# Modulated input projection, gated linear attention and pooling, output projection, normalisation

A Trainium2 kernel in Tile, and a series of changes to it. Each change is traced through the code, then its result is given.

The kernel multiplies normalised, modulated tokens by w_in, whose pooling columns `fold_pool` first multiplies by pool_w, in two halves of 1024 tokens, each as a 2×2 block product made of seven products (`quad`), with every operand split into high and low F32R parts. `granule` builds the seven weight operands of a step in six `w` slots and saves them to wsd, from which `granule_again` reloads them in the second half; the first half's token operands fill 28 `s` slots. Each step's result goes through pooling or through chunked attention with a carried state, and is stored in mix. After the step loop, mix is multiplied by w_out, normalised, gated and added to x. Dependencies between instructions are tracked automatically, and each tag's slots pass on when all accesses to the earlier tile have finished.

## The inputs

The reference program's inputs, by name, type and shape:

~~~text
x: float32 [1, 2048, 1024]
c: float32 [1, 1024]
norm_pre_w: float32 [1, 1024]
ada_w: float32 [1, 1024, 3072]
ada_b: float32 [1, 3072]
w_in: float32 [1, 1024, 6144]
pool_w: float32 [1, 4, 256, 256]
pool_scale: float32 [1, 1024]
hgrn_lower_bounds: float32 [1, 1024]
hgrn_norm_w: float32 [1, 128]
w_out: float32 [1, 2048, 1024]
norm_post_w: float32 [1, 1024]
~~~

## The kernel

This version passes the check below.

~~~python
from contextlib import nullcontext
import numpy as np
import concourse.bacc as bacc
import concourse.bass as bass
from concourse import mybir
from concourse.bass_utils import run_bass_kernel_spmd
from concourse.masks import make_identity
from concourse.tile import TileContext
F32 = mybir.dt.float32
F32R = mybir.dt.float32r
BF16 = mybir.dt.bfloat16
U8 = mybir.dt.uint8
AF = mybir.ActivationFunctionType
ALU = mybir.AluOpType
PSUM = bass.MemoryType.PSUM
DRAM = bass.MemoryType.DRAM
P = 128
D = 1024
KB = D // P
KH = KB // 2
T = 2048
DEPTH = 1
HALF = 1024
BLK = 512
C = 128
NC_ = BLK // C
HEADS = 8
WINDOWS = (2, 4, 8, 16)
GW = 256
EPS = 1e-6
U0, G0, Q0, F0, V0, H0 = 0, 1024, 2048, 3072, 4096, 5120
MB = 16
L_ = 16
def view(ap, offset, dims):
    return bass.AP(tensor=ap.tensor, offset=ap.offset + offset, ap=[ap.ap[0]] + [list(d) for d in dims])
def build(nc, tc, a):
    w_in = a["w_in"][0].rearrange("(k p) n -> p k n", p=P)
    w_out = a["w_out"][0].rearrange("(k p) n -> p k n", p=P)
    ada_w = a["ada_w"][0].rearrange("(p j) n -> p j n", j=KB)
    x = a["x"][0]
    out = a["out"][0]
    with tc.tile_pool(name="dram", bufs=1, space=DRAM) as dram, \
            tc.tile_pool(name="const", bufs=1) as cp, \
            tc.tile_pool(name="big", bufs=1) as big, \
            tc.tile_pool(name="psum", bufs=1, space=PSUM) as pp:
        wup = dram.tile([D, D], F32, name="wup")
        mix = dram.tile([T // P, P, MB, P], F32, name="mix")
        hsd = dram.tile([8, P, KH, BLK], F32, name="hsd")
        gnrow = dram.tile([1, D], F32, name="gnrow")
        wsd = [dram.tile([7, P, 2, BLK], F32, name=f"wsd{i}") for i in range(3 * KB)]
        def s_tile(name, shape=(P, 2, BLK), dt=F32R):
            return big.tile(list(shape), dt, name=name, tag="s", bufs=28)
        def w_tile(name):
            return big.tile([P, 2, BLK], F32R, name=name, tag="w", bufs=6)
        def raw_tile(name, shape, dt=F32):
            return big.tile(shape, dt, name=name, tag="raw", bufs=1)
        def bank(tag, shape=(P, BLK)):
            bufs = {"mm": 3, "lv": 2, "o": 1, "kv": 1, "tp": 1}[tag]
            return pp.tile(list(shape), F32, name="ps_" + tag, tag="ps_" + tag, bufs=bufs)
        ident = cp.tile([P, P], F32, name="ident")
        make_identity(nc, ident)
        ones = cp.tile([P, P], F32, name="ones")
        nc.vector.memset(ones, 1.0)
        mhalf = cp.tile([P, 4], F32, name="mhalf")
        nc.vector.memset(mhalf, -0.5)
        rc = cp.tile([P, 4, 16], F32, name="rc")
        for g, w in enumerate(WINDOWS):
            for t in range(w - 1):
                nc.gpsimd.memset(rc[:, g, t:t + 1], float(np.float32(w) / np.float32(t + 1)))
        accs = []
        for i in range(2):
            t_ = cp.tile([P, NC_, C], F32, name=f"attn{i}")
            d_ = cp.tile([P, NC_, 32], F32, name=f"diag{i}")
            nc.gpsimd.memset(t_, 0.0)
            nc.gpsimd.memset(d_, 0.0)
            accs.append((t_, d_))
        state = [cp.tile([P, P], F32, name=f"state{h}") for h in range(HEADS)]
        halo = cp.tile([P, KB, L_], F32, name="halo")
        nc.gpsimd.memset(halo, 0.0)
        vec = cp.tile([P, 64], F32, name="vec")
        af = cp.tile([P, KB], F32, name="af")
        lb = cp.tile([P, KB], F32, name="lb")
        omlb = cp.tile([P, KB], F32, name="omlb")
        nomlb = cp.tile([P, KB], F32, name="nomlb")
        def rstd_of(ss, n, inv):
            nc.gpsimd.tensor_scalar(ss, ss, inv, EPS, ALU.mult, ALU.add)
            nc.gpsimd.tensor_tensor(ss, ss, mhalf[:, 0:n], ALU.pow)
        loads = []
        def load(dst, src):
            with tc.issue_after(loads[-1]) if loads else nullcontext():
                loads.append(nc.sync.dma_start(dst, src).ins)
        def modulate(eng, dst, src, k):
            if eng is nc.scalar:
                return nc.scalar.activation(dst, src, AF.Identity, scale=af[:, k:k + 1], bias=sh[:, k:k + 1])
            else:
                eng.tensor_scalar(dst, src, af[:, k:k + 1], sh[:, k:k + 1], ALU.mult, ALU.add)
        def part(hi, lo, raw):
            nc.scalar.copy(hi, raw)
            nc.vector.tensor_tensor(lo, raw, hi.bitcast(F32), ALU.subtract)
        wsp_cm = tc.tile_pool(name="wsp", bufs=1)
        wsp = wsp_cm.__enter__()
        ws_cm = tc.tile_pool(name="ws", bufs=1)
        ws = ws_cm.__enter__()
        def short(name, tag, bufs=1, n=BLK, pool=None):
            return (pool or wsp).tile([P, n], F32, name=name, tag=tag, bufs=bufs)
        masks = {0: cp.tile([P, 32], U8, name="mask0"), 1: cp.tile([P, 16], U8, name="mask1")}
        for q in range(4):
            qs = slice(q * 32, (q + 1) * 32)
            nc.vector.tensor_copy(masks[0][qs], ident[qs, qs])
            nc.vector.tensor_copy(masks[1][qs], ident[qs, qs].rearrange("p (n two) -> p n two", two=2)[:, :, 0])
        mt = wsp.tile([P, 64], F32, name="mt", tag="hx", bufs=2)
        for m in (2, 4, 8, 16):
            n = 64 // m
            mv = mt.rearrange("p (n m) -> p n m", m=m)
            nc.gpsimd.memset(mt, 1.0)
            nc.gpsimd.affine_select(out=mv, in_=mv, compare_op=ALU.is_ge, fill=0.0, base=0,
                                    pattern=[[-2 * m, n], [0, m]], channel_multiplier=1)
            nc.gpsimd.affine_select(out=mv, in_=mv, compare_op=ALU.is_ge, fill=0.0, base=m - 1,
                                    pattern=[[2 * m, n], [0, m]], channel_multiplier=-1)
            masks[m] = cp.tile([P, 16], U8, name=f"mask{m}")
            for q in range(4):
                qs = slice(q * 32, (q + 1) * 32)
                nc.vector.tensor_copy(masks[m][qs], mt[qs, q * 16:(q + 1) * 16])
        wup_v = wup.rearrange("(k p) n -> p k n", p=P)
        names = ("A11", "S1", "S2", "A12", "S3", "S4", "A22")
        S = {}
        stage = {(b, h): [s_tile("xn", dt=F32) for _ in range(2)] for b in range(2) for h in range(2)}
        stage[1, 1][1] = ws.tile([P, 2, BLK], F32, name="xn", tag="qk", bufs=4)
        def operand(raws):
            r = []
            for raw in raws:
                hi, lo = s_tile("hi"), s_tile("lo")
                for k in range(2):
                    part(hi[:, k], lo[:, k], raw[:, k])
                    r.append((hi[:, k], lo[:, k]))
            return r
        def fold_pool(g):
            raws = [s_tile("uraw", (P, 4, GW), F32) for _ in range(2)]
            for k4 in range(2):
                load(raws[k4], w_in[:, k4 * 4:k4 * 4 + 4, U0 + g * GW:U0 + (g + 1) * GW])
            pw = ws.tile([P, 2, GW], F32, name="pw", tag="f", bufs=2)
            load(pw, a["pool_w"][0, g].rearrange("(b p) n -> p b n", p=P))
            wo = [s_tile("wo", (P, 4, GW), F32) for _ in range(2)]
            for k4 in range(2):
                wuT = wsp.tile([P, 2, BLK], F32, name="wuT", tag="x1", bufs=1) if g == 3 else \
                    big.tile([P, 2, BLK], F32, name="wuT", tag="w", bufs=6)
                for b in range(2):
                    ps = bank("lv")
                    for k in range(4):
                        nc.tensor.transpose(ps[:, k * P:(k + 1) * P], raws[k4][:, k, b * P:(b + 1) * P], ident)
                    nc.scalar.copy(wuT[:, b], ps)
                for k2 in range(0, 4, 2):
                    ps = bank("mm", (P, 2, GW))
                    for k in range(2):
                        for b in range(2):
                            nc.tensor.matmul(ps[:, k], wuT[:, b, (k2 + k) * P:(k2 + k + 1) * P], pw[:, b],
                                             start=b == 0, stop=b == 1)
                    nc.scalar.copy(wo[k4][:, k2:k2 + 2], ps)
            def store():
                for k4 in range(2):
                    nc.sync.dma_start(wup_v[:, k4 * 4:k4 * 4 + 4, g * GW:(g + 1) * GW], wo[k4])
            return store
        ct = cp.tile([P, KB], F32, name="ct")
        load(ct, a["c"][0].rearrange("(p j) -> p j", j=KB))
        rows = wsp.tile([P, P], F32, name="rows", tag="w0", bufs=2)
        nc.vector.memset(rows, 0.0)
        nc.scalar.dma_start(rows[0:8], a["norm_pre_w"][0].rearrange("(k p) -> k p", p=P))
        nc.scalar.dma_start(rows[8:32], a["ada_b"][0].rearrange("(k p) -> k p", p=P))
        nc.scalar.dma_start(rows[32:40], a["hgrn_lower_bounds"][0].rearrange("(k p) -> k p", p=P))
        nc.scalar.dma_start(rows[40:48], a["pool_scale"][0].rearrange("(k p) -> k p", p=P))
        nc.scalar.dma_start(rows[48:49], a["hgrn_norm_w"])
        b0 = cp.tile([P, KB], F32, name="b0")
        mx = cp.tile([P, KB], F32, name="mx")
        sm = cp.tile([P, KB], F32, name="sm")
        vps = bank("tp", (P, P))
        nc.tensor.transpose(vps, rows, ident)
        nc.vector.tensor_copy(vec, vps[:, 0:64])
        nc.vector.tensor_copy(b0, vec[:, 32:40])
        nc.vector.tensor_copy(mx, b0)
        nc.vector.tensor_tensor(b0, b0, mx, ALU.subtract)
        nc.scalar.activation(b0, b0, AF.Exp)
        nc.vector.tensor_copy(sm, b0)
        nc.vector.reciprocal(sm, sm)
        nc.vector.tensor_tensor(sm, b0, sm, ALU.mult)
        nc.vector.tensor_tensor(lb, sm, sm, ALU.subtract)
        nc.vector.tensor_scalar(omlb, lb, -1.0, 1.0, ALU.mult, ALU.add)
        nc.vector.tensor_scalar(nomlb, lb, 1.0, -1.0, ALU.mult, ALU.add)
        sc = cp.tile([P, KB], F32, name="sc")
        nc.scalar.activation(sc, ct, AF.Sigmoid)
        nc.vector.tensor_tensor(sc, sc, ct, ALU.mult)
        acc = [ws.tile([P, D], F32, name="acc", tag="qk", bufs=4) for _ in range(2)]
        def ada_part(half, j0):
            for j in range(j0, j0 + 2):
                t_ = s_tile("ada", (P, D), F32)
                load(t_, ada_w[:, j, half * D:(half + 1) * D])
                with tc.high_priority():
                    if j == 0:
                        nc.vector.tensor_scalar(acc[half], t_, sc[:, 0:1], None, ALU.mult)
                    else:
                        nc.vector.scalar_tensor_tensor(acc[half], t_, sc[:, j:j + 1], acc[half], ALU.mult, ALU.add)
        def first_x(s):
            xt = [s_tile("xt", (P, D), F32) for _ in range(2)]
            for i in range(2):
                load(xt[i], x[s * 256 + i * P:s * 256 + (i + 1) * P])
            with tc.high_priority():
                ss = wsp.tile([P, 2], F32, name="ss", tag="ss", bufs=4)
                for i in range(2):
                    junk = wsp.tile([P, D], BF16, name="junk", tag="junk", bufs=1)
                    nc.scalar.activation(junk, xt[i], AF.Square, accum_out=ss[:, i:i + 1])
                rstd_of(ss, 2, 1.0 / D)
                for i in range(2):
                    nc.vector.tensor_scalar(xt[i], xt[i], ss[:, i:i + 1], None, ALU.mult)
                for k in range(0, KB, 2):
                    ps = bank("kv" if k % 4 else "tp", (P, 2, 2 * P))
                    for kk in range(2):
                        for i in range(2):
                            nc.tensor.transpose(ps[:, kk, i * P:(i + 1) * P], xt[i][:, (k + kk) * P:(k + kk + 1) * P], ident)
                    nc.scalar.copy(stage[s // 2, k // KH][k % KH // 2][:, :, s % 2 * 256:(s % 2 + 1) * 256], ps)
        folded = [fold_pool(0), fold_pool(1)]
        for j in range(0, KB, 2):
            ada_part(1, j)
        first_x(0)
        first_x(1)
        folded.append(fold_pool(2))
        for j in range(0, KB, 2):
            ada_part(0, j)
        mod = bank("o", (P, 2, KB))
        sh = cp.tile([P, KB], F32, name="sh")
        with tc.high_priority():
            for half in (1, 0):
                for k in range(KB):
                    nc.tensor.matmul(mod[:, half, k:k + 1], acc[half][:, k * P:(k + 1) * P], ones[:, 0:1],
                                     start=True, stop=True)
                if half:
                    nc.vector.tensor_tensor(af, mod[:, 1], vec[:, 16:24], ALU.add)
                    nc.vector.scalar_tensor_tensor(af, af, 1.0, vec[:, 0:8], ALU.add, ALU.mult)
                else:
                    nc.vector.tensor_tensor(sh, mod[:, 0], vec[:, 8:16], ALU.add)
        def granule(no, parts, ld=nc.sync.dma_start, begin=None):
            raw = raw_tile("wraw", [P, KB, 2 * P])
            for i, (src, c0) in enumerate(parts):
                ld(raw[:, :, i * P:(i + 1) * P], src[:, :, c0:c0 + P])
            B11, B12 = raw[:, 0:KH, 0:P], raw[:, 0:KH, P:]
            B21, B22 = raw[:, KH:, 0:P], raw[:, KH:, P:]
            def put(src, i):
                w = w_tile("w")
                wv = w.rearrange("p s (k n) -> p s k n", n=P)
                part(wv[:, 0], wv[:, 1], src)
                if begin:
                    folded.append(lambda: nc.sync.dma_start(wsd[no][i], w.bitcast(F32)))
                else:
                    nc.sync.dma_start(wsd[no][i], w.bitcast(F32))
                return wv
            r = {}
            r[0] = put(B11, 0)
            if begin:
                r[3] = put(B21, 3)
            nc.gpsimd.tensor_tensor(B11, B12, B11, ALU.subtract)
            r[1] = put(B11, 1)
            nc.gpsimd.tensor_tensor(B12, B22, B12, ALU.subtract)
            nc.gpsimd.tensor_tensor(B11, B22, B11, ALU.subtract)
            r[2] = put(B11, 2)
            if not begin:
                r[3] = put(B21, 3)
            r[4] = put(B12, 4)
            r[5] = put(B22, 5)
            nc.gpsimd.tensor_tensor(B21, B21, B11, ALU.subtract)
            with tc.issue_after(begin) if begin else nullcontext():
                r[6] = put(B21, 6)
            return r
        def granule_again(no):
            pair = raw_tile("wpair", [P, 2, 2, BLK], F32R)
            nc.sync.dma_start(pair.bitcast(F32), wsd[no][0:2].rearrange("o p s n -> p o s n"))
            r = [pair[:, 0], pair[:, 1]]
            for i in range(2, 7):
                w = w_tile("w")
                nc.sync.dma_start(w.bitcast(F32), wsd[no][i])
                r.append(w)
            return [w.rearrange("p s (k n) -> p s k n", n=P) for w in r]
        def product(ps, w, s, start):
            for k in range(KH):
                for a_, b_ in ((0, 0), (0, 1), (1, 0)):
                    nc.tensor.matmul(ps, w[:, a_, k], s[k][b_], start=start and k == a_ == b_ == 0,
                                     stop=k == KH - 1 and a_ == 1, skip_group_check=not start)
        def quad(W, c12, c21, c22, begin=None):
            X, Z, Y = bank("mm"), bank("mm"), bank("mm")
            product(X, W[0], S["A11"], True)
            with tc.high_priority():
                nc.scalar.copy(c21, X)
            if begin:
                product(X, W[3], S["A12"], False)
                begin()
            product(Z, W[1], S["S1"], True)
            with tc.high_priority():
                nc.scalar.copy(c22, Z)
                nc.gpsimd.tensor_tensor(c22, c22, c21, ALU.add)
            product(Y, W[2], S["S2"], True)
            with tc.high_priority():
                nc.vector.tensor_tensor(c12, Y, c21, ALU.add)
            if not begin:
                product(X, W[3], S["A12"], False)
            product(Y, W[4], S["S3"], False)
            with tc.high_priority():
                nc.vector.tensor_tensor(c22, Y, c22, ALU.add)
            product(Z, W[5], S["S4"], False)
            with tc.high_priority():
                nc.vector.tensor_tensor(c12, Z, c12, ALU.add)
            product(Y, W[6], S["A22"], False)
            with tc.high_priority():
                nc.vector.tensor_tensor(c21, Y, c21, ALU.add)
            return X
        def first_block():
            for n in ("A11", "A12"):
                S[n] = []
                for j in range(2):
                    hi, lo = s_tile("hi"), s_tile("lo")
                    for k in range(2):
                        kb = (n == "A12") * KH + 2 * j + k
                        t_ = stage[0, kb // KH][j][:, k]
                        last = modulate(nc.scalar, hi[:, k], t_, kb)
                        modulate(nc.gpsimd if k else nc.vector, t_, t_, kb)
                        nc.vector.tensor_tensor(lo[:, k], t_, hi[:, k].bitcast(F32), ALU.subtract)
                        S[n].append((hi[:, k], lo[:, k]))
            return last.ins
        def first_sums():
            A11, A12, A21, A22 = stage[0, 0], stage[0, 1], stage[1, 0], stage[1, 1]
            S1 = [s_tile("s1", dt=F32) for _ in range(2)]
            for j in range(2):
                for k in range(2):
                    for h, t_ in ((0, A21[j][:, k]), (1, A22[j][:, k])):
                        modulate(nc.scalar if h == 0 else nc.gpsimd if k else nc.vector, t_, t_, h * KH + 2 * j + k)
                    nc.vector.tensor_tensor(S1[j][:, k], A21[j][:, k], A22[j][:, k], ALU.add)
                    nc.gpsimd.tensor_tensor(A21[j][:, k], A11[j][:, k], A21[j][:, k], ALU.subtract)
                    nc.vector.tensor_tensor(A11[j][:, k], S1[j][:, k], A11[j][:, k], ALU.subtract)
            S["S1"] = operand(S1)
            S["S2"] = operand(A11)
            for j in range(2):
                for k in range(2):
                    nc.gpsimd.tensor_tensor(A12[j][:, k], A12[j][:, k], A11[j][:, k], ALU.subtract)
            S["S3"] = operand(A21)
            S["S4"] = operand(A12)
            S["A22"] = operand(A22)
        def second_sums(i):
            n = P // 2
            xt = wsp.tile([P, D], F32, name="x1", tag="x1", bufs=1)
            for b in range(2):
                t = HALF + b * BLK + i * n
                nc.sync.dma_start(xt[b * n:(b + 1) * n], x[t:t + n])
            ss = wsp.tile([P, 1], F32, name="ss1", tag="ss1", bufs=2)
            junk = wsp.tile([P, D], BF16, name="junk", tag="junk", bufs=1)
            nc.scalar.activation(junk, xt, AF.Square, accum_out=ss)
            rstd_of(ss, 1, 1.0 / D)
            nc.vector.tensor_scalar(xt, xt, ss, None, ALU.mult)
            for k4 in range(0, KH, 2):
                ps = bank("tp", (P, 2, 2, P))
                for k in range(2):
                    for j in range(2):
                        kk = k4 + k + j * KH
                        nc.tensor.transpose(ps[:, k, j], xt[:, kk * P:(kk + 1) * P], ident)
                for k in range(2):
                    hc = short("hc", "hc", n=2 * P).rearrange("p (j t) -> p j t", t=n)
                    hs = short("hs", "hs", n=2 * P).rearrange("p (j t) -> p j t", t=n)
                    for j in range(2):
                        to = hc[:, 2 * j:2 * j + 2].rearrange("p b t -> p (b t)")
                        modulate(nc.scalar, to, ps[:, k, j], k4 + k + j * KH)
                    A11, A21, A12, A22 = (hc[:, j] for j in range(4))
                    S1, S2, S3, S4 = (hs[:, j] for j in range(4))
                    nc.gpsimd.tensor_tensor(S1, A21, A22, ALU.add)
                    nc.gpsimd.tensor_tensor(S2, S1, A11, ALU.subtract)
                    nc.gpsimd.tensor_tensor(S3, A11, A21, ALU.subtract)
                    nc.gpsimd.tensor_tensor(S4, A12, S2, ALU.subtract)
                    for j, t_ in ((0, hc), (4, hs)):
                        nc.sync.dma_start(hsd[j:j + 4, :, k4 + k, i * n:(i + 1) * n].rearrange("j p t -> p j t"), t_)
        def load_sums():
            of = {"A11": 0, "A12": 2, "A22": 3, "S1": 4, "S2": 5, "S3": 6, "S4": 7}
            for n in names:
                raws = [s_tile("sum", dt=F32), ws.tile([P, 2, BLK], F32, name="sum", tag="qk", bufs=4) if n == names[-1] else s_tile("sum", dt=F32)]
                for j, raw in enumerate(raws):
                    nc.sync.dma_start(raw, hsd[of[n], :, 2 * j:2 * j + 2])
                S[n] = operand(raws)
        def gate_row():
            gn = wsp.tile([P, D], F32, name="gn", tag="x1", bufs=1)
            for j in range(KB):
                for n in range(2):
                    ns = slice(n * BLK, (n + 1) * BLK)
                    t_ = short("adag", "junk")
                    nc.sync.dma_start(t_, ada_w[:, j, 2 * D + n * BLK:2 * D + (n + 1) * BLK])
                    if j == 0:
                        nc.vector.tensor_scalar(gn[:, ns], t_, sc[:, 0:1], None, ALU.mult)
                    else:
                        nc.vector.scalar_tensor_tensor(gn[:, ns], t_, sc[:, j:j + 1], gn[:, ns], ALU.mult, ALU.add)
            for n in range(4):
                ns = slice(n * 2 * P, (n + 1) * 2 * P)
                b_, w_ = (short("rowb", tag, n=2 * P)[0:1] for tag in ("hc", "hs"))
                nc.sync.dma_start(b_, a["ada_b"][:, 2 * D + n * 2 * P:2 * D + (n + 1) * 2 * P])
                nc.sync.dma_start(w_, a["norm_post_w"][:, ns])
                ps = bank("lv", (P, 2 * P))
                nc.tensor.matmul(ps, ones, gn[:, ns], start=True, stop=True)
                nc.vector.tensor_tensor(b_, ps[0:1], b_, ALU.add)
                nc.vector.tensor_tensor(b_, b_, w_, ALU.mult)
                nc.sync.dma_start(gnrow[:, ns], b_)
        def store_mix(kb, t0, src):
            j = t0 // P
            nc.sync.dma_start(mix[j:j + NC_, :, kb].rearrange("j p t -> p j t"), src.rearrange("p (j t) -> p j t", t=P))
        def pool_block(kb, t0, ue, last_ue, gate, pre):
            g = kb // 2
            win = WINDOWS[g]
            L = win - 1
            sg = short("sg", "og", 3)
            with tc.high_priority():
                nc.scalar.activation(sg, gate, AF.Sigmoid)
                nc.vector.tensor_tensor(sg, gate, sg, ALU.mult)
            nc.gpsimd.tensor_copy(ue[:, 0:L_], last_ue)
            s_ = short("s_", "w0", 2, n=L_ + BLK)
            nc.vector.tensor_tensor(s_[:, 2:], ue[:, 2:], ue[:, 1:-1], ALU.add)
            d = 2
            while d < win:
                s2 = short("s2", "wh", n=L_ + BLK)
                lo_ = 2 * d
                nc.vector.tensor_tensor(s2[:, lo_:], s_[:, lo_:], s_[:, lo_ - d:-d], ALU.add)
                s_, d = s2, 2 * d
                if d < win:
                    s3 = short("s3", "w0", 2, n=L_ + BLK)
                    lo_ = 2 * d
                    nc.vector.tensor_tensor(s3[:, lo_:], s_[:, lo_:], s_[:, lo_ - d:-d], ALU.add)
                    s_, d = s3, 2 * d
            if t0 == 0:
                nc.vector.tensor_tensor(s_[:, L_:L_ + L], s_[:, L_:L_ + L], rc[:, g, 0:L], ALU.mult)
            dd = s_[:, L_:]
            nc.vector.scalar_tensor_tensor(dd, dd, 1.0 / win, ue[:, L_:], ALU.mult, ALU.subtract)
            nc.vector.tensor_tensor(sg, sg, dd, ALU.mult)
            store_mix(kb, t0, sg)
        def pool_step(kb, base, W):
            ue = [short("ue", "vc", 2, L_ + BLK) for _ in range(2)]
            gx = short("gx", "hx", 2)
            X = quad(W, ue[0][:, L_:], gx, ue[1][:, L_:])
            pool_block(kb, base, ue[0], halo[:, kb], X, None)
            pool_block(kb, base + BLK, ue[1], ue[0][:, BLK:], gx, None)
            nc.gpsimd.tensor_copy(halo[:, kb], ue[1][:, BLK:])
        def fq_step(hd, W, begin=None):
            qk = [ws.tile([P, 2, BLK], F32, name="qk", tag="qk", bufs=4) for _ in range(2)]
            fs = [short("f", "f", 2, pool=ws) for _ in range(2)]
            X = quad(W, qk[0][:, 0], fs[1], qk[1][:, 0], begin)
            nc.scalar.activation(fs[0], X, AF.Sigmoid)
            nc.scalar.activation(fs[1], fs[1], AF.Sigmoid)
            r = []
            for b in range(2):
                f, Q, K = fs[b], qk[b][:, 0], qk[b][:, 1]
                nc.scalar.activation(K, f, AF.Identity, scale=nomlb[:, hd:hd + 1], bias=omlb[:, hd:hd + 1])
                nc.scalar.activation(f, f, AF.Identity, scale=omlb[:, hd:hd + 1], bias=lb[:, hd:hd + 1])
                tcn = short("tcn", "tcn", 2, pool=ws)
                td = ws.tile([P, NC_], F32, name="td", tag="td", bufs=4)
                tm = {1: f}
                o, src, n = 0, f, BLK
                while n > NC_:
                    sv = src.rearrange("p (n two) -> p n two", two=2)
                    n //= 2
                    dst = tcn[:, o:o + n] if n > NC_ else td
                    nc.gpsimd.tensor_tensor(dst, sv[:, :, 0], sv[:, :, 1], ALU.mult)
                    tm[BLK // n] = dst
                    src, o = dst, o + n
                r.append((qk[b], tm))
            return r
        def attn_unit(hd, b, qk, tm):
            attn, diag = accs[b]
            Q, K = qk[:, 0], qk[:, 1]
            f = tm[1]
            def sums(w, m):
                n = 32 >> m
                ps = bank("lv", (P, NC_ * n))
                for q in range(4):
                    nc.tensor.matmul(ps[q * 32:(q + 1) * 32], ones[:, 0:32], view(w, q * n, [(4 * n, NC_), (1, n)]),
                                     start=True, stop=True)
                dst = diag if m == 0 else view(diag[:, 0, :], 1, [(32, NC_), (2, n)])
                mk = view(masks[m][:, :], 0, [(0, NC_), (1, n)])
                nc.vector.copy_predicated(dst, mk, ps.rearrange("p (c t) -> p c t", t=n))
            w0 = short("w0", "w0", 2)
            nc.vector.tensor_tensor(w0, Q, K, ALU.mult)
            sums(w0, 0)
            nc.vector.tensor_tensor(Q, Q, f, ALU.mult)
            Qp, Kp = (t_.rearrange("p (n two) -> p n two", two=2) for t_ in (Q, K))
            w1 = short("w1", "w0", 2, n=BLK // 2)
            nc.gpsimd.tensor_tensor(w1, Qp[:, :, 1], Kp[:, :, 0], ALU.mult)
            sums(w1, 1)
            def place(m, data):
                n = 16 // m
                dst = view(diag[:, 0, :], m, [(32, NC_), (2 * m, n), (1, m)])
                mk = view(masks[m][:, :], 0, [(0, NC_), (m, n), (1, m)])
                nc.vector.copy_predicated(dst, mk, view(data, 0, [(16, NC_), (m, n), (1, m)]))
            def update(m):
                n = BLK // (2 * m)
                tv = tm[m]
                if m == 1:
                    dst = view(Q, 1, [(BLK - 1, 2), (2, n)])
                    t_ = view(tv[:, 0:1], 0, [(1, 2), (2, n)])
                else:
                    dst = view(Q, m, [(BLK - m, 2), (2 * m, n), (1, m)])
                    t_ = view(tv[:, 0:1], 0, [(1, 2), (2, n), (0, m)])
                nc.vector.tensor_tensor(dst, dst, t_, ALU.mult)
            update(1)
            for m in (2, 4, 8, 16):
                ps = bank("lv", (P, NC_ * 16))
                for c in range(NC_):
                    for q in range(4):
                        t = c * C + q * 32
                        nc.tensor.matmul(ps[q * 32:(q + 1) * 32, c * 16:(c + 1) * 16], K[:, t:t + 32],
                                         view(Q, t + m, [(2 * m, 16 // m), (1, m)]), start=True, stop=True)
                place(m, ps)
                update(m)
            for q in range(4):
                qs = slice(q * 32, (q + 1) * 32)
                nc.scalar.copy(attn[qs, :, qs], diag[qs])
            ps = bank("lv", (P, NC_, 32))
            for c in range(NC_):
                for q in (0, 2):
                    t = c * C + q * 32
                    nc.tensor.matmul(ps[q * 32:(q + 1) * 32, c], K[:, t:t + 32], Q[:, t + 32:t + 64],
                                     start=True, stop=True)
            for q in (0, 2):
                eng = nc.vector.tensor_copy if q else nc.scalar.copy
                qs = slice(q * 32, (q + 1) * 32)
                eng(attn[qs, :, (q + 1) * 32:(q + 2) * 32], ps[qs])
            update(32)
            ps = bank("lv", (P, NC_, 64))
            for c in range(NC_):
                t = c * C
                nc.tensor.matmul(ps[0:64, c], K[:, t:t + 64], Q[:, t + 64:t + 128], start=True, stop=True)
            nc.scalar.copy(attn[0:64, :, 64:128], ps[0:64])
            update(64)
            return attn, qk, tm[C]
        def hv_step(W):
            vc = [short("vc", "vc", 2, L_ + BLK) for _ in range(2)]
            gx = short("gx", "hx", 2)
            X = quad(W, vc[0][:, 0:BLK], gx, vc[1][:, 0:BLK])
            r = []
            for b in range(2):
                pre = gx if b else X
                g = short("g", "g", 2, pool=ws)
                nc.scalar.activation(g, pre, AF.Sigmoid)
                nc.vector.tensor_tensor(g, pre, g, ALU.mult)
                ps = bank("tp", (P, NC_, P))
                for c in range(NC_):
                    nc.tensor.transpose(ps[:, c], vc[b][:, c * C:(c + 1) * C], ident)
                v = ws.tile([P, NC_, P], F32, name="v", tag="v", bufs=2)
                nc.scalar.copy(v, ps)
                r.append((v, g))
            return r
        def out_unit(hd, t0, attn, qk, td, v, g):
            first = t0 == 0
            Q, K = qk[:, 0], qk[:, 1]
            ps = bank("tp", (P, NC_, P))
            for c in range(NC_):
                nc.tensor.transpose(ps[:, c], K[:, c * C:(c + 1) * C], ident)
            kd = ws.tile([P, NC_, P], F32, name="kd", tag="kd", bufs=1)
            nc.scalar.copy(kd, ps)
            kv = bank("kv", (P, NC_, P))
            for c in range(NC_):
                nc.tensor.matmul(kv[:, c], kd[:, c], v[:, c], start=True, stop=True)
            sx = ws.tile([P, NC_ - 1, P], F32, name="sx", tag="sx", bufs=1)
            st = state[hd]
            ops = bank("o", (P, NC_, P))
            for c in range(NC_):
                s_in = st if c == 0 else sx[:, c - 1]
                s_out = st if c == NC_ - 1 else sx[:, c]
                zero = first and c == 0
                nc.tensor.matmul(ops[:, c], attn[:, c], v[:, c], start=True, stop=zero)
                if not zero:
                    nc.tensor.matmul(ops[:, c], Q[:, c * C:(c + 1) * C], s_in, start=False, stop=True)
                    nc.vector.scalar_tensor_tensor(s_out, s_in, td[:, c:c + 1], kv[:, c], ALU.mult, ALU.add)
                else:
                    nc.vector.tensor_copy(s_out, kv[:, c])
            og = short("og", "og", 3).rearrange("p (c v) -> p c v", v=P)
            ss = ws.tile([P, NC_], F32, name="ss", tag="ss", bufs=4)
            for c in range(NC_):
                nc.scalar.activation(og[:, c], ops[:, c], AF.Square, accum_out=ss[:, c:c + 1])
            rstd_of(ss, NC_, 1.0 / P)
            nc.vector.tensor_tensor(og, ops, view(ss, 0, [(1, NC_), (0, P)]), ALU.mult)
            ps = bank("tp", (P, NC_, P))
            for c in range(NC_):
                nc.tensor.transpose(ps[:, c], og[:, c], ident)
            nc.vector.tensor_tensor(g, ps.rearrange("p c t -> p (c t)"), g, ALU.mult)
            store_mix(KB + hd, t0, g)
        w_res = {}
        def load_w_out(i):
            raws = raw_tile("woraw", [P, 2, D]) if i % 2 == 0 else None
            for j in range(2):
                k = 2 * i + j
                raw = raws[:, j] if raws else big.tile([P, D], F32, name="woraw", tag="w", bufs=6)
                nc.sync.dma_start(raw, w_out[:, k])
                s = vec[:, 40 + k:41 + k] if k < KB else vec[:, 48:49]
                for n in range(2):
                    ns = slice(n * BLK, (n + 1) * BLK)
                    w = s_tile("wout") if i < 7 else w_tile("wout")
                    nc.scalar.activation(w[:, 0], raw[:, ns], AF.Copy, scale=s)
                    nc.vector.scalar_tensor_tensor(w[:, 1], raw[:, ns], s, w[:, 0].bitcast(F32), ALU.mult, ALU.subtract)
                    w_res[k, n] = w[:, 0], w[:, 1]
        fin = []
        mixes = []
        gnb = []
        def load_mix(t):
            hi = fin[0].tile([P, MB, P], F32R, name="mix_hi", tag="hi", bufs=2)
            lo = fin[0].tile([P, MB, P], F32R, name="mix_lo", tag="lo", bufs=1)
            for k in range(0, MB, 8):
                mp = fin[0].tile([P, 8, P], F32, name="mp", tag="mp", bufs=1)
                nc.sync.dma_start(mp, mix[t][:, k:k + 8])
                part(hi[:, k:k + 8], lo[:, k:k + 8], mp)
            return hi, lo
        steps = []
        for half in range(2):
            for hd in range(HEADS):
                steps.append((half, "fq", hd))
                if half == 0 and hd >= 1:
                    steps.append((half, "pool", hd - 1))
                if half == 0 and hd == HEADS - 1:
                    steps.append((half, "pool", hd))
                steps.append((half, "hv", hd))
                if half == 1 and hd >= 2:
                    steps.append((half, "pool", hd - 2))
            steps += [] if half == 0 else [(half, "pool", KB - 2), (half, "pool", KB - 1)]
        def columns(step):
            half, what, n = step
            if what == "fq":
                return (w_in, F0 + n * P), (w_in, Q0 + n * P)
            if what == "hv":
                return (w_in, H0 + n * P), (w_in, V0 + n * P)
            return (w_in, G0 + n * P), (wup_v, n * P)
        def weights(step, ld=nc.sync.dma_start, begin=None):
            no = ("fq", "hv", "pool").index(step[1]) * KB + step[2]
            return granule_again(no) if step[0] else granule(no, columns(step), ld, begin)
        with tc.high_priority():
            begun = first_block()
        W = weights(steps[0], load, begun)
        def second_block():
            first_x(2)
            first_x(3)
            folded.append(fold_pool(3))
            with tc.issue_after(loads[-1]):
                for store in folded:
                    store()
            first_sums()
        pending = []
        for i, step in enumerate(steps):
            half, what, n = step
            base = half * HALF
            if i and steps[i - 1][0] != half:
                load_sums()
            nxt = weights(steps[i + 1]) if 0 < i < len(steps) - 1 else None
            if what == "fq":
                fq = fq_step(n, W, None if i else second_block)
                nxt = nxt or weights(steps[1])
                pending = [attn_unit(n, b, *fq[b]) for b in range(2)]
            elif what == "hv":
                vg = hv_step(W)
                for b in range(2):
                    out_unit(n, base + b * BLK, *pending[b], *vg[b])
            else:
                pool_step(n, base, W)
            if half == 0 and what == "hv" and n < HEADS - 2:
                second_sums(n)
            if half == 0 and what == "pool" and n in (2, 4):
                second_sums(HEADS - 4 + n // 2 + 1)
            if half == 1 and what == "hv" and n == 3:
                gate_row()
            W = nxt
            if half == 1 and what == "hv" and n == HEADS - 1:
                ws_cm.__exit__(None, None, None)
                fin_cm = tc.tile_pool(name="fin", bufs=1)
                fin.append(fin_cm.__enter__())
        mixes.append(load_mix(0))
        for i in range(MB // 2):
            load_w_out(i)
        mixes.append(load_mix(1))
        gn = w_tile("gnb").bitcast(F32).rearrange("p s n -> p (s n)")
        nc.sync.dma_start(gn, gnrow[0].partition_broadcast(P))
        for t in range(T // P):
            ts = slice(t * P, (t + 1) * P)
            final = t == T // P - 1
            xt = wsp.tile([P, D], F32, name="xf", tag="x1", bufs=1)
            nc.sync.dma_start(xt, x[ts])
            hi, lo = mixes.pop(0)
            yb = [bank("mm"), bank("lv")]
            todo = [(k, a_, s, n) for k in range(MB) for a_, s in ((hi, 0), (hi, 1), (lo, 0)) for n in range(2)]
            if final:
                todo.sort(key=lambda q_: q_[3])
            for k, a_, s, n in todo:
                nc.tensor.matmul(yb[n], a_[:, k], w_res[k, n][s],
                                 start=k == 0 and a_ is hi and s == 0, stop=k == MB - 1 and a_ is lo)
            if t + 2 < T // P:
                mixes.append(load_mix(t + 2))
            ss = wsp.tile([P, 2], F32, name="ssy", tag="ss", bufs=4)
            ot = raw_tile("ot", [P, D]) if t % 2 else big.tile([P, D], F32, name="ot", tag="w", bufs=6)
            for n in range(2):
                ns = slice(n * BLK, (n + 1) * BLK)
                nc.scalar.activation(ot[:, ns], yb[n], AF.Square, accum_out=ss[:, n:n + 1])
            nc.vector.tensor_tensor(ss[:, 0:1], ss[:, 0:1], ss[:, 1:2], ALU.add)
            rstd_of(ss[:, 0:1], 1, 1.0 / D)
            for n in range(2):
                ns = slice(n * BLK, (n + 1) * BLK)
                nc.vector.scalar_tensor_tensor(ot[:, ns], yb[n], ss[:, 0:1], gn[:, ns], ALU.mult, ALU.mult)
                nc.vector.tensor_tensor(ot[:, ns], ot[:, ns], xt[:, ns], ALU.add)
                if final:
                    nc.sync.dma_start(out[ts, ns], ot[:, ns])
            if not final:
                nc.sync.dma_start(out[ts], ot)
        fin_cm.__exit__(None, None, None)
        wsp_cm.__exit__(None, None, None)
def kernel(x, c, norm_pre_w, ada_w, ada_b, w_in, pool_w, pool_scale,
           hgrn_lower_bounds, hgrn_norm_w, w_out, norm_post_w):
    arrays = dict(x=x, c=c, norm_pre_w=norm_pre_w, ada_w=ada_w, ada_b=ada_b, w_in=w_in, pool_w=pool_w,
                  pool_scale=pool_scale, hgrn_lower_bounds=hgrn_lower_bounds, hgrn_norm_w=hgrn_norm_w,
                  w_out=w_out, norm_post_w=norm_post_w)
    arrays = {k: np.ascontiguousarray(np.asarray(v)) for k, v in arrays.items()}
    nc = bacc.Bacc("TRN2", target_bir_lowering=False, num_devices=1, dynamic_dma_scratch_size=1024)
    a = {k: nc.dram_tensor(k, v.shape, mybir.dt.from_np(v.dtype), kind="ExternalInput").ap()
         for k, v in arrays.items()}
    a["out"] = nc.dram_tensor("out_0_dram", arrays["x"].shape, F32, kind="ExternalOutput").ap()
    with TileContext(nc, schedule_with_timeline_sim=True) as tc:
        build(nc, tc, a)
    r = run_bass_kernel_spmd(nc, [arrays], core_ids=[0])
    return r.results[0]["out_0_dram"]
~~~

## The check

Each version is built for the chip and then run in the instruction-level simulator with its race detector on. The run must end, and the outputs must be finite and agree with the reference within bounds. A version can fail by a data race (a PSUM bank conflict among them), a semaphore race, a deadlock, NaN or inf, wrong values, a read of memory that it has not written, or a refusal by the build. The simulator fills memory that was never written with NaN and refuses most reads of bytes that still belong to an earlier tile. Tile gives a tile its slot at its first write; tiles of one tag take their slots in the order in which the code first writes them, while other ready work may be reordered; a deadlock over slots is found when the kernel is built.

## Change 1, to the kernel above

~~~diff
--- before.py
+++ after.py
@@ -91,7 +91,7 @@
                 loads.append(nc.sync.dma_start(dst, src).ins)
         def modulate(eng, dst, src, k):
             if eng is nc.scalar:
-                return nc.scalar.activation(dst, src, AF.Identity, scale=af[:, k:k + 1], bias=sh[:, k:k + 1])
+                nc.scalar.activation(dst, src, AF.Identity, scale=af[:, k:k + 1], bias=sh[:, k:k + 1])
             else:
                 eng.tensor_scalar(dst, src, af[:, k:k + 1], sh[:, k:k + 1], ALU.mult, ALU.add)
         def part(hi, lo, raw):
@@ -142,8 +142,7 @@
             load(pw, a["pool_w"][0, g].rearrange("(b p) n -> p b n", p=P))
             wo = [s_tile("wo", (P, 4, GW), F32) for _ in range(2)]
             for k4 in range(2):
-                wuT = wsp.tile([P, 2, BLK], F32, name="wuT", tag="x1", bufs=1) if g == 3 else \
-                    big.tile([P, 2, BLK], F32, name="wuT", tag="w", bufs=6)
+                wuT = big.tile([P, 2, BLK], F32, name="wuT", tag="w", bufs=6)
                 for b in range(2):
                     ps = bank("lv")
                     for k in range(4):
@@ -236,7 +235,7 @@
                     nc.vector.scalar_tensor_tensor(af, af, 1.0, vec[:, 0:8], ALU.add, ALU.mult)
                 else:
                     nc.vector.tensor_tensor(sh, mod[:, 0], vec[:, 8:16], ALU.add)
-        def granule(no, parts, ld=nc.sync.dma_start, begin=None):
+        def granule(no, parts, ld=nc.sync.dma_start, begin=False):
             raw = raw_tile("wraw", [P, KB, 2 * P])
             for i, (src, c0) in enumerate(parts):
                 ld(raw[:, :, i * P:(i + 1) * P], src[:, :, c0:c0 + P])
@@ -246,10 +245,7 @@
                 w = w_tile("w")
                 wv = w.rearrange("p s (k n) -> p s k n", n=P)
                 part(wv[:, 0], wv[:, 1], src)
-                if begin:
-                    folded.append(lambda: nc.sync.dma_start(wsd[no][i], w.bitcast(F32)))
-                else:
-                    nc.sync.dma_start(wsd[no][i], w.bitcast(F32))
+                nc.sync.dma_start(wsd[no][i], w.bitcast(F32))
                 return wv
             r = {}
             r[0] = put(B11, 0)
@@ -265,8 +261,7 @@
             r[4] = put(B12, 4)
             r[5] = put(B22, 5)
             nc.gpsimd.tensor_tensor(B21, B21, B11, ALU.subtract)
-            with tc.issue_after(begin) if begin else nullcontext():
-                r[6] = put(B21, 6)
+            r[6] = put(B21, 6)
             return r
         def granule_again(no):
             pair = raw_tile("wpair", [P, 2, 2, BLK], F32R)
@@ -282,14 +277,14 @@
                 for a_, b_ in ((0, 0), (0, 1), (1, 0)):
                     nc.tensor.matmul(ps, w[:, a_, k], s[k][b_], start=start and k == a_ == b_ == 0,
                                      stop=k == KH - 1 and a_ == 1, skip_group_check=not start)
-        def quad(W, c12, c21, c22, begin=None):
+        def quad(W, c12, c21, c22, begin=False):
             X, Z, Y = bank("mm"), bank("mm"), bank("mm")
             product(X, W[0], S["A11"], True)
             with tc.high_priority():
                 nc.scalar.copy(c21, X)
             if begin:
                 product(X, W[3], S["A12"], False)
-                begin()
+                first_sums()
             product(Z, W[1], S["S1"], True)
             with tc.high_priority():
                 nc.scalar.copy(c22, Z)
@@ -317,11 +312,10 @@
                     for k in range(2):
                         kb = (n == "A12") * KH + 2 * j + k
                         t_ = stage[0, kb // KH][j][:, k]
-                        last = modulate(nc.scalar, hi[:, k], t_, kb)
+                        modulate(nc.scalar, hi[:, k], t_, kb)
                         modulate(nc.gpsimd if k else nc.vector, t_, t_, kb)
                         nc.vector.tensor_tensor(lo[:, k], t_, hi[:, k].bitcast(F32), ALU.subtract)
                         S[n].append((hi[:, k], lo[:, k]))
-            return last.ins
         def first_sums():
             A11, A12, A21, A22 = stage[0, 0], stage[0, 1], stage[1, 0], stage[1, 1]
             S1 = [s_tile("s1", dt=F32) for _ in range(2)]
@@ -437,7 +431,7 @@
             pool_block(kb, base, ue[0], halo[:, kb], X, None)
             pool_block(kb, base + BLK, ue[1], ue[0][:, BLK:], gx, None)
             nc.gpsimd.tensor_copy(halo[:, kb], ue[1][:, BLK:])
-        def fq_step(hd, W, begin=None):
+        def fq_step(hd, W, begin=False):
             qk = [ws.tile([P, 2, BLK], F32, name="qk", tag="qk", bufs=4) for _ in range(2)]
             fs = [short("f", "f", 2, pool=ws) for _ in range(2)]
             X = quad(W, qk[0][:, 0], fs[1], qk[1][:, 0], begin)
@@ -624,30 +618,27 @@
             if what == "hv":
                 return (w_in, H0 + n * P), (w_in, V0 + n * P)
             return (w_in, G0 + n * P), (wup_v, n * P)
-        def weights(step, ld=nc.sync.dma_start, begin=None):
+        def weights(step, ld=nc.sync.dma_start, begin=False):
             no = ("fq", "hv", "pool").index(step[1]) * KB + step[2]
             return granule_again(no) if step[0] else granule(no, columns(step), ld, begin)
+        W = weights(steps[0], load, True)
         with tc.high_priority():
-            begun = first_block()
-        W = weights(steps[0], load, begun)
-        def second_block():
-            first_x(2)
-            first_x(3)
-            folded.append(fold_pool(3))
-            with tc.issue_after(loads[-1]):
-                for store in folded:
-                    store()
-            first_sums()
+            first_block()
+        first_x(2)
+        first_x(3)
+        folded.append(fold_pool(3))
+        with tc.issue_after(loads[-1]):
+            for store in folded:
+                store()
         pending = []
         for i, step in enumerate(steps):
             half, what, n = step
             base = half * HALF
             if i and steps[i - 1][0] != half:
                 load_sums()
-            nxt = weights(steps[i + 1]) if 0 < i < len(steps) - 1 else None
+            nxt = weights(steps[i + 1]) if i + 1 < len(steps) else None
             if what == "fq":
-                fq = fq_step(n, W, None if i else second_block)
-                nxt = nxt or weights(steps[1])
+                fq = fq_step(n, W, i == 0)
                 pending = [attn_unit(n, b, *fq[b]) for b in range(2)]
             elif what == "hv":
                 vg = hv_step(W)
~~~

The change calls weights before first_block, moves first_x(2), first_x(3), fold_pool(3) and the stores ahead of the step loop, and takes every wuT from tag `w`. Two things are to be checked: whether fold_pool(3)'s wuT, following r[6] in tag `w`, gets a slot without waiting for work behind its own `mm` banks, and whether every wsd and wup store precedes the reads of its data.

Tag `w` has 6 slots. After the six wuT tiles of folds 0 to 2, its first writes are r[0], r[3], r[1], r[2], r[4], r[5], then r[6], then fold_pool(3)'s wuT. In tag `ps_mm`, fold_pool(3) now runs before the step loop, so its four banks `bank("mm", (P, 2, GW))` come ahead of X.

The first six operands fill `w`, so r[6]'s copy in `part` waits for one of them. The earliest to be read is r[0], in `product(X, W[0], S["A11"], True)`. X waits behind fold_pool(3)'s banks. The matmuls that write those banks read wuT, and `nc.scalar.copy(wuT[:, b], ps)` waits for a `w` slot behind r[6]. The circle is closed: both `lv` banks keep transposes that cannot be copied out, and the first `wraw` stays held because r[6] has not read B21.

The stores are in order: `put` writes wsd, which only `granule_again` reads in the second half, and the wup stores precede every pool granule in the code. The build ends in a deadlock over slots.

Verdict: it deadlocks.

Result: the version deadlocked.

~~~text
DeadlockException: Deadlock detected!
Tile x1_2314 (needed by I-2315, InstDMACopy from kernel.py::342) is waiting for a slot of tag 'x1' (without tag= or offset=, a tile's tag is its name) of pool 'wsp' (bufs=1); all of that tag's slots are held by x1_1477.
Tile wraw_765 (needed by I-766, InstDMACopy from kernel.py::241) is waiting for a slot of tag 'raw' of pool 'big' (bufs=1); all of that tag's slots are held by wraw_558.
Tile w_589 (needed by I-590, InstTensorCopy from kernel.py::98) is waiting for a slot of tag 'w' (without tag= or offset=, a tile's tag is its name) of pool 'big' (bufs=6); all of that tag's slots are held by w_561, w_565, w_570, w_576, w_580, w_584.
[cut]
~~~

## Change 2, to the kernel above

~~~diff
--- before.py
+++ after.py
@@ -140,22 +140,29 @@
                 load(raws[k4], w_in[:, k4 * 4:k4 * 4 + 4, U0 + g * GW:U0 + (g + 1) * GW])
             pw = ws.tile([P, 2, GW], F32, name="pw", tag="f", bufs=2)
             load(pw, a["pool_w"][0, g].rearrange("(b p) n -> p b n", p=P))
+            pwh = ws.tile([P, 2, GW], F32R, name="pwh", tag="v", bufs=2)
+            pwl = ws.tile([P, 2, GW], F32R, name="pwl", tag="g", bufs=2)
+            nc.gpsimd.tensor_copy(pwh, pw)
+            nc.gpsimd.tensor_tensor(pwl, pw, pwh.bitcast(F32), ALU.subtract)
+            wuT = {}
             wo = [s_tile("wo", (P, 4, GW), F32) for _ in range(2)]
-            for k4 in range(2):
-                wuT = wsp.tile([P, 2, BLK], F32, name="wuT", tag="x1", bufs=1) if g == 3 else \
-                    big.tile([P, 2, BLK], F32, name="wuT", tag="w", bufs=6)
+            for k4 in range(0, KB, 4):
                 for b in range(2):
                     ps = bank("lv")
                     for k in range(4):
-                        nc.tensor.transpose(ps[:, k * P:(k + 1) * P], raws[k4][:, k, b * P:(b + 1) * P], ident)
-                    nc.scalar.copy(wuT[:, b], ps)
-                for k2 in range(0, 4, 2):
+                        nc.tensor.transpose(ps[:, k * P:(k + 1) * P], raws[k4 // 4][:, k, b * P:(b + 1) * P], ident)
+                    w = wuT[b, k4] = w_tile("wuT")
+                    part(w[:, 0], w[:, 1], ps)
+                for k2 in range(k4, k4 + 4, 2):
                     ps = bank("mm", (P, 2, GW))
                     for k in range(2):
+                        ds = slice((k2 - k4 + k) * P, (k2 - k4 + k + 1) * P)
                         for b in range(2):
-                            nc.tensor.matmul(ps[:, k], wuT[:, b, (k2 + k) * P:(k2 + k + 1) * P], pw[:, b],
-                                             start=b == 0, stop=b == 1)
-                    nc.scalar.copy(wo[k4][:, k2:k2 + 2], ps)
+                            w = wuT[b, k4]
+                            nc.tensor.matmul(ps[:, k], w[:, 0, ds], pwh[:, b], start=b == 0, stop=False)
+                            nc.tensor.matmul(ps[:, k], w[:, 0, ds], pwl[:, b], start=False, stop=False)
+                            nc.tensor.matmul(ps[:, k], w[:, 1, ds], pwh[:, b], start=False, stop=b == 1)
+                    nc.scalar.copy(wo[k4 // 4][:, k2 - k4:k2 - k4 + 2], ps)
             def store():
                 for k4 in range(2):
                     nc.sync.dma_start(wup_v[:, k4 * 4:k4 * 4 + 4, g * GW:(g + 1) * GW], wo[k4])
~~~

The change makes fold_pool multiply split high and low F32R parts of wuT and pw, with wuT tiles under tag `w` for every group. Two things are to be checked: whether the three matmuls per b accumulate into ps[:, k] as one group giving the full product, and whether both wuT tiles of each fold_pool(3) pass find `w` slots while quad holds the first granule's operands.

For each `ps[:, k]` six matmuls run in turn: three for b = 0, opened by `start=b == 0`, and three for b = 1, closed by `stop=b == 1`. They add high·high, high·low and low·high, the terms `product` uses. The PSUM page of the Trainium skill says an opening matmul clears the written-bits of its whole bank; k = 1 opens after k = 0 is complete, so the sums hold.

Tag `w` has 6 slots, filled by r[0], r[3], r[1], r[2], r[4], r[5]. Ahead of `begin()` only the two products into X read any, W[0] and W[3], so two slots return; their stores wait for their own splits and fold_pool(3)'s loads, not for its matmuls. r[6] takes one and `wuT[0, 0]` the other, and `wuT[1, 0]` needs a third.

`wuT[0, 0]` stays held, since its later matmuls follow b = 1 matmuls. r[1], r[2], r[4], r[5] and r[6] are read through Z and Y, first written after fold_pool(3)'s four `mm` banks. The third of those banks needs `wuT[0, 4]`, behind `wuT[1, 0]` in tag `w`. The circle closes, and the build deadlocks.

Verdict: it deadlocks.

Result: the version deadlocked.

~~~text
DeadlockException: Deadlock detected!
Tile x1_2482 (needed by I-2483, InstDMACopy from kernel.py::355) is waiting for a slot of tag 'x1' (without tag= or offset=, a tile's tag is its name) of pool 'wsp' (bufs=1); all of that tag's slots are held by x1_1645.
Tile wuT_875 (needed by I-876, InstTensorCopy from kernel.py::98) is waiting for a slot of tag 'w' of pool 'big' (bufs=6); all of that tag's slots are held by w_726, w_731, w_734, w_737, w_741, wuT_867.
Tile wraw_1410 (needed by I-1411, InstDMACopy from kernel.py::249) is waiting for a slot of tag 'raw' of pool 'big' (bufs=1); all of that tag's slots are held by wraw_1141.
[cut]
~~~

## Change 3, to the kernel above

~~~diff
--- before.py
+++ after.py
@@ -246,10 +246,7 @@
                 w = w_tile("w")
                 wv = w.rearrange("p s (k n) -> p s k n", n=P)
                 part(wv[:, 0], wv[:, 1], src)
-                if begin:
-                    folded.append(lambda: nc.sync.dma_start(wsd[no][i], w.bitcast(F32)))
-                else:
-                    nc.sync.dma_start(wsd[no][i], w.bitcast(F32))
+                nc.sync.dma_start(wsd[no][i], w.bitcast(F32))
                 return wv
             r = {}
             r[0] = put(B11, 0)
@@ -282,14 +279,14 @@
                 for a_, b_ in ((0, 0), (0, 1), (1, 0)):
                     nc.tensor.matmul(ps, w[:, a_, k], s[k][b_], start=start and k == a_ == b_ == 0,
                                      stop=k == KH - 1 and a_ == 1, skip_group_check=not start)
-        def quad(W, c12, c21, c22, begin=None):
+        def quad(W, c12, c21, c22, begin=False):
             X, Z, Y = bank("mm"), bank("mm"), bank("mm")
             product(X, W[0], S["A11"], True)
             with tc.high_priority():
                 nc.scalar.copy(c21, X)
             if begin:
                 product(X, W[3], S["A12"], False)
-                begin()
+                first_sums()
             product(Z, W[1], S["S1"], True)
             with tc.high_priority():
                 nc.scalar.copy(c22, Z)
@@ -437,7 +434,7 @@
             pool_block(kb, base, ue[0], halo[:, kb], X, None)
             pool_block(kb, base + BLK, ue[1], ue[0][:, BLK:], gx, None)
             nc.gpsimd.tensor_copy(halo[:, kb], ue[1][:, BLK:])
-        def fq_step(hd, W, begin=None):
+        def fq_step(hd, W, begin=False):
             qk = [ws.tile([P, 2, BLK], F32, name="qk", tag="qk", bufs=4) for _ in range(2)]
             fs = [short("f", "f", 2, pool=ws) for _ in range(2)]
             X = quad(W, qk[0][:, 0], fs[1], qk[1][:, 0], begin)
@@ -630,24 +627,21 @@
         with tc.high_priority():
             begun = first_block()
         W = weights(steps[0], load, begun)
-        def second_block():
-            first_x(2)
-            first_x(3)
-            folded.append(fold_pool(3))
-            with tc.issue_after(loads[-1]):
-                for store in folded:
-                    store()
-            first_sums()
+        first_x(2)
+        first_x(3)
+        folded.append(fold_pool(3))
+        with tc.issue_after(loads[-1]):
+            for store in folded:
+                store()
         pending = []
         for i, step in enumerate(steps):
             half, what, n = step
             base = half * HALF
             if i and steps[i - 1][0] != half:
                 load_sums()
-            nxt = weights(steps[i + 1]) if 0 < i < len(steps) - 1 else None
+            nxt = weights(steps[i + 1]) if i + 1 < len(steps) else None
             if what == "fq":
-                fq = fq_step(n, W, None if i else second_block)
-                nxt = nxt or weights(steps[1])
+                fq = fq_step(n, W, i == 0)
                 pending = [attn_unit(n, b, *fq[b]) for b in range(2)]
             elif what == "hv":
                 vg = hv_step(W)
~~~

The change moves second_block's loads, fold and stores ahead of the step loop, leaves only first_sums inside quad, requests steps[1]'s weights before fq_step, and stores wsd directly. Two things are to be checked: whether fold_pool(3)'s `mm` banks, now ahead of X, can be written and freed without anything that waits for X, and whether r[6] and steps[1]'s granule obtain `w` and `wraw` slots without a cycle.

fold_pool(3) writes four `mm` banks ahead of X. Their matmuls read pw and a wuT in `x1`, a slot with no earlier user; the second wuT follows the first one's eight matmuls. `nc.scalar.copy(wo[k4][:, k2:k2 + 2], ps)` empties each bank into an `s` tile. Live in `s` are 6 earlier wo, 4 + 3 stage tiles and 8 operand tiles, 21 of 28; two raws and two wo make 25, and the xt tiles before them are freed by transposes. None of this reads X, so X gets its bank.

Tag `w` gives r[0], r[3], r[1], r[2], r[4], r[5] its 6 slots. r[0] returns after its direct store and `product(X, W[0], S["A11"], True)`, and r[6] takes that slot, its copy behind `begun`. Reading B21 for r[6] frees `wraw` for steps[1]. That granule's first six tiles take the slots of r[3], r[1], r[2], r[4], r[5] and r[6] as step 0's products finish; its seventh follows hv_step's first product. No product of step 0 reads a steps[1] tile, so there is no cycle.

Verdict: it passes the check.

Result: the version passed the check.
